# Level updates of the chunked triangular inverse: full-width products, a new PSUM bank assignment, and split waits between the tensor and vector engines

A Trainium2 kernel in raw Bass, reviewed for correctness before it was run.

## The reference

~~~python
import jax, jax.numpy as jnp
from jax import lax
import numpy as np
D_MODEL = 1024
BATCH = 1
SEQ = 256
DEPTH = 1
PLE_DIM = 256
HEAD_DIM = 64
FOX_HEADS = 8
RWKV_HEADS = 8
FOX_WIDTH = FOX_HEADS * HEAD_DIM
RWKV_WIDTH = RWKV_HEADS * HEAD_DIM
MIX_WIDTH = FOX_WIDTH + RWKV_WIDTH
Q_BLOCK = 128
DECAY_LORA = 64
ICLR_LORA = 64
GATE_LORA = 128
FOX_IN = 4 * FOX_WIDTH + FOX_HEADS
RWKV_IN = 3 * RWKV_WIDTH + DECAY_LORA + ICLR_LORA + GATE_LORA
IN_WIDTH = FOX_IN + RWKV_IN
FOX_SPLIT_IDX = (FOX_WIDTH, 2 * FOX_WIDTH, 3 * FOX_WIDTH, 4 * FOX_WIDTH)
RWKV_SPLIT_IDX = (RWKV_WIDTH, 2 * RWKV_WIDTH, 3 * RWKV_WIDTH,
                  3 * RWKV_WIDTH + DECAY_LORA, 3 * RWKV_WIDTH + DECAY_LORA + ICLR_LORA)
N_EXPERTS = 32
TOP_K = 4
EXPERT_FF = 1024
SWIGLU_LIMIT = 7.0
SWIGLU_ALPHA = 1.702
MOE_BLOCK = 256
NORM_EPS = 1e-6
GN_EPS = 64e-5
kernel_name = "fox_rwkv7_hybrid_moe_ple_block"
def rmsnorm(x, g):
    xf = x.astype(jnp.float32)
    y = xf * lax.rsqrt(jnp.mean(xf * xf, axis=-1, keepdims=True) + NORM_EPS)
    return (y * g.astype(jnp.float32)).astype(x.dtype)
def token_shift(z):
    return jnp.pad(z[:, :-1], ((0, 0), (1, 0), (0, 0)))
def fox_attention(q, k, v, log_f):
    B, S, H, Dh = q.shape
    nblk = S // Q_BLOCK
    c = jnp.cumsum(log_f, axis=1)
    c_keys = c.transpose(0, 2, 1)
    qb = q.reshape(B, nblk, Q_BLOCK, H, Dh).transpose(1, 0, 2, 3, 4)
    cb = c.reshape(B, nblk, Q_BLOCK, H).transpose(1, 0, 3, 2)
    kpos = jnp.arange(S)
    scale = HEAD_DIM ** -0.5
    def block(args):
        i, q_i, c_i = args
        s = jnp.einsum('bqhd,bkhd->bhqk', q_i, k, preferred_element_type=jnp.float32) * scale
        s = s + (c_i[..., :, None] - c_keys[..., None, :])
        qpos = i * Q_BLOCK + jnp.arange(Q_BLOCK)
        s = jnp.where(kpos[None, :] <= qpos[:, None], s, -jnp.inf)
        pr = jax.nn.softmax(s, axis=-1)
        return jnp.einsum('bhqk,bkhd->bqhd', pr.astype(v.dtype), v)
    out = lax.map(block, (jnp.arange(nblk), qb, cb))
    return out.transpose(1, 0, 2, 3, 4).reshape(B, S, H, Dh)
def rwkv7_recurrence(r, w, k, v, a, b):
    B, S, H, N = r.shape
    def step(state, inp):
        r_t, w_t, k_t, v_t, a_t, b_t = inp
        sa = jnp.einsum('bhvk,bhk->bhv', state, a_t)
        state = (state * w_t[:, :, None, :] + sa[..., None] * b_t[:, :, None, :]
                 + v_t[..., None] * k_t[:, :, None, :])
        return state, jnp.einsum('bhvk,bhk->bhv', state, r_t)
    xs = tuple(t.transpose(1, 0, 2, 3) for t in (r, w, k, v, a, b))
    _, y = lax.scan(step, jnp.zeros((B, H, N, N), jnp.float32), xs)
    return y.transpose(1, 0, 2, 3)
def rwkv7_time_mix(z_all, mu, w0, w2, a0, a2, g2, k_k, k_a, r_k, ln_w, ln_b):
    B, S, _ = z_all.shape
    f32 = jnp.float32
    z = (z_all + (token_shift(z_all) - z_all) * mu).astype(f32)
    r, k, v, zw, za, zg = jnp.split(z, RWKV_SPLIT_IDX, axis=-1)
    w_log = -jax.nn.softplus(-(w0.astype(f32) + jnp.tanh(zw) @ w2.astype(f32))) - 0.5
    decay = jnp.exp(-jnp.exp(w_log))
    a = jax.nn.sigmoid(a0.astype(f32) + za @ a2.astype(f32))
    g = jax.nn.sigmoid(zg) @ g2.astype(f32)
    heads = lambda t: t.reshape(B, S, RWKV_HEADS, HEAD_DIM)
    kk = heads(k * k_k.astype(f32))
    kk = kk / jnp.maximum(jnp.sqrt(jnp.sum(kk * kk, axis=-1, keepdims=True)), 1e-12)
    k = k * (1.0 + (a - 1.0) * k_a.astype(f32))
    rh, kh, vh, ah = heads(r), heads(k), heads(v), heads(a)
    y = rwkv7_recurrence(rh, heads(decay), kh, vh, -kk, kk * ah)
    mean = jnp.mean(y, axis=-1, keepdims=True)
    var = jnp.mean(jnp.square(y - mean), axis=-1, keepdims=True)
    y = ((y - mean) * lax.rsqrt(var + GN_EPS)).reshape(B, S, RWKV_WIDTH)
    y = y * ln_w.astype(f32) + ln_b.astype(f32)
    bonus = jnp.sum(rh * kh * r_k.astype(f32), axis=-1, keepdims=True) * vh
    y = (y + bonus.reshape(B, S, RWKV_WIDTH)) * g
    return y.astype(z_all.dtype)
def moe_ffn(h, w_router, b_router, w_gu, b_gu, w_down, b_down):
    B, S, D = h.shape
    xt = h.reshape(-1, D)
    N = xt.shape[0]
    NK = N * TOP_K
    logits = (xt @ w_router).astype(jnp.float32) + b_router.astype(jnp.float32)
    top_val, top_idx = lax.top_k(logits, TOP_K)
    gates = jax.nn.softmax(top_val, axis=-1)
    flat_e = top_idx.reshape(-1)
    flat_tok = jnp.arange(NK) // TOP_K
    order = jnp.argsort(flat_e)
    e_sorted, tok_sorted, g_sorted = flat_e[order], flat_tok[order], gates.reshape(-1)[order]
    counts = jnp.bincount(flat_e, length=N_EXPERTS)
    group_start = jnp.cumsum(counts) - counts
    padded = ((counts + MOE_BLOCK - 1) // MOE_BLOCK) * MOE_BLOCK
    pad_end = jnp.cumsum(padded)
    pad_start = pad_end - padded
    dest = pad_start[e_sorted] + (jnp.arange(NK) - group_start[e_sorted])
    n_blocks = -(-NK // MOE_BLOCK) + N_EXPERTS
    P = n_blocks * MOE_BLOCK
    pad_tok = jnp.full((P,), N, jnp.int32).at[dest].set(tok_sorted.astype(jnp.int32))
    pad_gate = jnp.zeros((P,), jnp.float32).at[dest].set(g_sorted)
    block_e = jnp.clip(jnp.searchsorted(pad_end, jnp.arange(n_blocks) * MOE_BLOCK, side='right'),
                       0, N_EXPERTS - 1)
    def expert_block(args):
        idx, gt, e = args
        xb = jnp.take(xt, idx, axis=0, mode='fill', fill_value=0)
        hh = (xb @ w_gu[e] + b_gu[e]).astype(jnp.float32)
        glu = jnp.minimum(hh[:, :EXPERT_FF], SWIGLU_LIMIT)
        lin = jnp.clip(hh[:, EXPERT_FF:], -SWIGLU_LIMIT, SWIGLU_LIMIT)
        act = (glu * jax.nn.sigmoid(SWIGLU_ALPHA * glu) * (lin + 1.0)).astype(xt.dtype)
        return (act @ w_down[e] + b_down[e]).astype(jnp.float32) * gt[:, None]
    y_pad = lax.map(expert_block, (pad_tok.reshape(n_blocks, MOE_BLOCK),
                                   pad_gate.reshape(n_blocks, MOE_BLOCK), block_e))
    out = jnp.zeros((N, D), jnp.float32).at[pad_tok].add(y_pad.reshape(P, D), mode='drop')
    return out.astype(h.dtype).reshape(B, S, D)
def setup_inputs(seed: int = 0) -> dict:
    key = jax.random.key(seed)
    ks = iter(jax.random.split(key, 40))
    L = DEPTH
    f32 = jnp.float32
    def nrm(shape, scale):
        return jax.random.normal(next(ks), shape, f32) * scale
    def gain(shape):
        return 1.0 + nrm(shape, 0.05)
    def unif(shape, lo, hi):
        return jax.random.uniform(next(ks), shape, f32, minval=lo, maxval=hi)
    return {
        "x": nrm((BATCH, SEQ, D_MODEL), 1.0),
        "p": nrm((DEPTH, BATCH, SEQ, PLE_DIM), 1.0),
        "mix_norm": gain((L, D_MODEL)),
        "w_in": nrm((L, D_MODEL, IN_WIDTH), D_MODEL ** -0.5),
        "fox_f_bias": unif((L, FOX_HEADS), 1.0, 5.0),
        "fox_q_norm": gain((L, HEAD_DIM)),
        "fox_k_norm": gain((L, HEAD_DIM)),
        "rwkv_mu": unif((L, RWKV_IN), 0.0, 1.0),
        "rwkv_w0": unif((L, RWKV_WIDTH), -6.5, -1.5),
        "rwkv_w2": nrm((L, DECAY_LORA, RWKV_WIDTH), 0.1),
        "rwkv_a0": nrm((L, RWKV_WIDTH), 0.1),
        "rwkv_a2": nrm((L, ICLR_LORA, RWKV_WIDTH), 0.1),
        "rwkv_g2": nrm((L, GATE_LORA, RWKV_WIDTH), GATE_LORA ** -0.5),
        "rwkv_k_k": 0.85 + nrm((L, RWKV_WIDTH), 0.02),
        "rwkv_k_a": 1.0 + nrm((L, RWKV_WIDTH), 0.02),
        "rwkv_r_k": nrm((L, RWKV_HEADS, HEAD_DIM), 0.1),
        "rwkv_ln_w": gain((L, RWKV_WIDTH)),
        "rwkv_ln_b": nrm((L, RWKV_WIDTH), 0.01),
        "w_out": nrm((L, MIX_WIDTH, D_MODEL), MIX_WIDTH ** -0.5),
        "moe_norm": gain((L, D_MODEL)),
        "w_router": nrm((L, D_MODEL, N_EXPERTS), D_MODEL ** -0.5),
        "b_router": nrm((L, N_EXPERTS), 0.01),
        "w_gu": nrm((L, N_EXPERTS, D_MODEL, 2 * EXPERT_FF), D_MODEL ** -0.5),
        "b_gu": nrm((L, N_EXPERTS, 2 * EXPERT_FF), 0.01),
        "w_down": nrm((L, N_EXPERTS, EXPERT_FF, D_MODEL), EXPERT_FF ** -0.5),
        "b_down": nrm((L, N_EXPERTS, D_MODEL), 0.01),
        "ple_norm": gain((L, D_MODEL)),
        "w_ple_gate": nrm((L, D_MODEL, D_MODEL), D_MODEL ** -0.5),
        "w_ple_proj": nrm((L, PLE_DIM, D_MODEL), PLE_DIM ** -0.5),
        "final_norm": gain((D_MODEL,)),
    }
def reference(x, p, mix_norm, w_in, fox_f_bias, fox_q_norm, fox_k_norm, rwkv_mu, rwkv_w0, rwkv_w2,
              rwkv_a0, rwkv_a2, rwkv_g2, rwkv_k_k, rwkv_k_a, rwkv_r_k, rwkv_ln_w, rwkv_ln_b, w_out,
              moe_norm, w_router, b_router, w_gu, b_gu, w_down, b_down, ple_norm, w_ple_gate,
              w_ple_proj, final_norm):
    B, S, _ = x.shape
    for i in range(DEPTH):
        h = rmsnorm(x, mix_norm[i])
        z = h @ w_in[i]
        z_fox, z_rwkv = z[..., :FOX_IN], z[..., FOX_IN:]
        fq, fk, fv, fog, ff = jnp.split(z_fox, FOX_SPLIT_IDX, axis=-1)
        hd = lambda t: t.reshape(B, S, FOX_HEADS, HEAD_DIM)
        q = rmsnorm(hd(fq), fox_q_norm[i])
        k = rmsnorm(hd(fk), fox_k_norm[i])
        log_f = jax.nn.log_sigmoid(ff.astype(jnp.float32) + fox_f_bias[i].astype(jnp.float32))
        fox_out = fox_attention(q, k, hd(fv), log_f).reshape(B, S, FOX_WIDTH) * jax.nn.sigmoid(fog)
        rwkv_out = rwkv7_time_mix(z_rwkv, rwkv_mu[i], rwkv_w0[i], rwkv_w2[i], rwkv_a0[i], rwkv_a2[i],
                                  rwkv_g2[i], rwkv_k_k[i], rwkv_k_a[i], rwkv_r_k[i],
                                  rwkv_ln_w[i], rwkv_ln_b[i])
        x = x + jnp.concatenate([fox_out, rwkv_out], axis=-1) @ w_out[i]
        x = x + moe_ffn(rmsnorm(x, moe_norm[i]), w_router[i], b_router[i], w_gu[i], b_gu[i],
                        w_down[i], b_down[i])
        gate = jax.nn.sigmoid(rmsnorm(x, ple_norm[i]) @ w_ple_gate[i])
        x = x + gate * (p[i] @ w_ple_proj[i])
    return rmsnorm(x, final_norm)
_drawn_inputs = setup_inputs
def setup_inputs(seed=0):
    import zlib
    import numpy as np
    out = dict(_drawn_inputs(seed))
    spreads = {}
    factors = {'fox_q_norm': 3.666,
     'fox_k_norm': 3.784,
     'rwkv_k_k': 2.892,
     'rwkv_ln_b': 4.426,
     'b_gu': 8.0,
     'b_down': 8.0,
     'ple_norm': 6.95}
    for name, (base, spread) in spreads.items():
        noise = np.random.default_rng([zlib.crc32(name.encode()), seed]).standard_normal(out[name].shape)
        drawn = base * np.exp(spread * noise) if base else spread * noise
        out[name] = __import__('jax').numpy.asarray(drawn.astype(out[name].dtype))
    for name, factor in factors.items():
        out[name] = (out[name] * factor).astype(out[name].dtype)
    return out
~~~

## The kernel before

This version passed the check below.

Parts that the change does not touch are left out, as marked.

~~~python
from contextlib import ExitStack
import concourse.bass as bass
from concourse import mybir
F32 = mybir.dt.float32
F16 = mybir.dt.float16
I32 = mybir.dt.int32
ALU = mybir.AluOpType
ACT = mybir.ActivationFunctionType
AX = mybir.AxisListType
P = 128
D = 1024
SEQ = 256
TB = SEQ // P
KD = D // P
PLE = 256
HD = 64
NHEAD = 8
NJ = NHEAD * HD // P
CH = 64
NC = SEQ // CH
NE = 32
TOPK = 4
FF = 1024
KF = FF // P
LIMIT = 7.0
SALPHA = 1.702
EPS = 1e-6
GN_EPS = 64e-5
DECAY = 0.6065306597126334
SLOTS = 64
NCH = SEQ // SLOTS
NITEM = NE + SEQ * TOPK // SLOTS
IW = NITEM + 1
NSLOT = 6
PW = 512
FAR = 1000.0
PLACE = (8, 9, 0, 1, 2, 10, 3, 6, 11, 7, 4, 5, 12, 13, 14)
NEXTRA = 3
NHALF = 7
PAD = -3.0e38
FOXW, RW0 = NHEAD * HD, 4 * NHEAD * HD + NHEAD
ZP = [(RW0 + 3 * FOXW, 256), (RW0 + FOXW, PW), (RW0, PW), (RW0 + 2 * FOXW, PW),
      (0, PW), (FOXW, PW), (3 * FOXW, PW), (2 * FOXW, PW)]
Z_PIECE = [0] * 2 + [1] * 4 + [2] * 4 + [3] * 4 + [4] * 4 + [5] * 4 + [6] * 4
NZ = len(Z_PIECE)
N_SHIFT = 14
Z_DONE = [2, 6, 10, 14, 18, 22, 26, NZ + 3]
# ... lines 48 to 53 left out
CONST, NCONST = layout([("blk", P), ("inclT", CH), ("strictT", CH), ("m0", CH)]
                       + [(f"m{k}T", CH) for k in range(6)]
                       + [("eye", CH), ("causal", P), ("reset", SEQ), ("tri", P), ("ones", SEQ),
                          ("iota_s", 2 * SLOTS), ("delta", NHEAD), ("iota_i", IW), ("thr", 1), ("fold", NE), ("fold8", NHEAD), ("eval", P),
                          ("far", P)])
PARAM, NPARAM = layout([("mix", KD), ("moe", KD), ("ple", KD), ("mu", N_SHIFT), ("w0", NJ), ("a0", NJ), ("k_k", NJ),
                        ("k_a", NJ), ("r_k", NJ), ("ln_w", NJ), ("ln_b", NJ), ("qn", 1), ("kn", 1), ("fb", 1), ("ident", P)])
NPAIR = NHEAD // 2
LEVELS = range(1, 6)
ASIDE = ("zh", "qsq", "ffa", "fc", "qn", "kn", "ffe", "qexp", "kexp", "fg")
MIX_ORDER = [("z", 18), ("z", 19), ("ma", 0), ("z", 20), ("aa", 0), ("z", 21), ("z", 22),
# ... lines 65 to 72 left out
PE_STEPS = ([f"hT{k}" for k in range(KD)] + ["z0", "z1"] + [f"z{n}" for n in range(2, 7)] + ["uwua"]
# ... lines 74 to 77 left out
ON_VECTOR = {"ma": ["at"], "aa": ["aa", "mq1", "cen"], "qsq": ["qsq"], "ffa": ["ffabs"], "fc": ["fc"],
             "qn": ["qn", "ksqf"], "kn": ["kn"]}
ON_SCALAR = {"qss": ["qln"], "kss": ["kln"], "qexp": ["qrs"], "kexp": ["krs"],
             "ff": ["ffh"], "ffe": ["ffe", "ffl"], "fg": ["fg"]}
mixv, mixa = [], []
for kind, n in MIX_ORDER:
# ... lines 84 to 87 left out
    elif kind == "q":
        mixv += [f"mq{n + 1}"] * (n < 5) + {3: ["mks"], 5: ["mki"]}.get(n, [])
        mixa += [f"q{n}"] + {1: ["kp"], 2: ["vp"], 4: ["bp"]}.get(n, [])
    elif kind in ("t", "tt"):
        mixv += [f"t{n}"] * (kind == "t") + [f"tt{n}"]
# ... lines 93 to 106 left out
DVE_STEPS = (["init", "hn0", "hn1"] + [f"hT{k}" for k in range(0, KD, 2)]
# ... lines 108 to 111 left out
ACT_STEPS = (["ssq0", "rstd0", "ssq1", "rstd1"] + [f"hT{k}" for k in range(1, KD, 2)]
# ... lines 113 to 115 left out
def fox_rwkv7_moe_ple(nc, t, out):
    with ExitStack() as ctx:
        def sb(name, shape, dt=F32):
            return ctx.enter_context(nc.sbuf_tensor(name, shape, dt))
        def sem(name):
            return ctx.enter_context(nc.semaphore(name))
        PS = ctx.enter_context(nc.psum_tensor("PS", [P, 8, 512], F32))
        PSF = PS[:, :, :].rearrange("p b n -> p (b n)")
# ... lines 124 to 128 left out
        B = sb("B", [P, 15, D])
        FG = sb("FG", [P, NJ, SEQ])
        FV = sb("FV", [P, TB, FOXW])
        rz = sb("rz", [P, 4, SEQ + 4])
        LZ = sb("LZ", [P, 2, SEQ])
        lora = sb("lora", [P, 2 * FOXW])
        wff = sb("wff", [P, KD, NHEAD])
        wr = sb("wr", [P, KD, NE])
        brt = sb("brt", [P, NE])
        S = sb("S", [P, 2, NJ * HD])
        XU = sb("XU", [P, 2, NJ * HD])
        WC = sb("WC", [P, NJ * NC])
        col = sb("col", [P, 32])
        epsc = sb("epsc", [P, 4])
        stash = sb("stash", [P, 9 * PW])
        EI = sb("EI", [1, 64], I32)
        RI = sb("RI", [P, IW, TB])
        GI = sb("GI", [P, IW, TB])
        bT = FG[:, 0:2, :].rearrange("p a b -> p (a b)")
        def c_(name):
            return con[:, CONST[name][0]:CONST[name][1]]
        def p_(name, i=0):
            a = PARAM[name][0] + i
            return prm[:, a:a + 1]
        ident = prm[:, PARAM["ident"][0]:PARAM["ident"][1]]
        def flat(i):
            return B[:, PLACE[i], :]
        def b4(i):
            return flat(i).rearrange("p (j t) -> p j t", j=NJ)
        def b16(i):
            return flat(i).rearrange("p (g c) -> p g c", g=NJ * NC)
        def q_at(k):
            return 13 if k < 5 else 4
        def level_half(i, k, bit):
            return b16(i).rearrange("p g (a s b) -> p g a s b", s=2, b=1 << k)[:, :, :, bit, :]
        def bank(b, w=512):
            return PS[:, b, 0:w]
        def banks16(b):
            return PSF[:, b * 512:b * 512 + 1024].rearrange("p (g c) -> p g c", g=16)
        def two(b):
            return PSF[:, b * 512:b * 512 + 1024]
        xs = xq[:, :].rearrange("p (b d) -> p b d", b=TB)
        QT = xq[:, 0:D].rearrange("p (j t) -> p j t", j=NJ)
        KT = xq[:, D:2 * D].rearrange("p (j t) -> p j t", j=NJ)
        scale_x = [B[:, PLACE[b], 0:P] for b in range(TB)]
        AR = B[:, PLACE[10]:PLACE[10] + 2, :].rearrange("p a n -> p (a n)").rearrange("p (g s c) -> p g s c", g=16, s=2)
        rzf = rz[:, :, :].rearrange("p a b -> p (a b)")[:, 0:1024]
        att = [a[:, 0:768].rearrange("p (h n) -> p h n", h=2) for a in (rzf, lora)]
        attT = flat(1)[:, 0:768]
        mixT = hT
        PP = B[:, 12, :].rearrange("p (b n) -> p b n", b=TB)
        extra = [B[:, 4 * a:4 * a + 4, :].rearrange("p a n -> p (a n)") for a in range(NEXTRA)]
        h2T = B[:, 12:14, :].rearrange("p a n -> p (a n)").rearrange("p (k t) -> p k t", k=KD)
        wgate = ring[:, 3:5, :]
        gfin = ring[:, 5, 0:D]
        gate, junk = ring[:, 0, 0:2 * D], ring[:, 1, :]
        wproj0 = hT[:, :, :].rearrange("p a b -> p (a b)")[:, 0:2 * PW].rearrange("p (k n) -> p k n", k=2)
        wproj1 = B[:, 13, 0:PW], B[:, 13, PW:2 * PW]
        centre = XU[:, 0, 0:CH]
        pTt = XU[:, :, :].rearrange("p a n -> p (a n)").rearrange("p (k t) -> p k t", k=2)
        ht2 = hT[:, :, :].rearrange("p a b -> p (a b)")
        dead = CONST["blk"][0]
        bdn = con[:, dead:dead + PW]
        early = (B[:, 13, 0:PW], B[:, 13, PW:2 * PW], LZ[:, :, :].rearrange("p a b -> p (a b)"),
                 con[:, dead + PW:dead + 2 * PW], FG[:, 2:4, :].rearrange("p a b -> p (a b)"), stash[:, 8 * PW:9 * PW])
        kept = stash[:, 0:8 * PW]
        NEARLY, KEPT_ITEM = len(early), 17
# ... lines 196 to 202 left out
        PM = rzf[:, 0:TB * SLOTS].rearrange("p (b t) -> p b t", b=TB)
        PG = rzf[:, 128:128 + 2 * TB * SLOTS].rearrange("p (b t) -> p b t", b=TB)
        GTs = rzf[:, 512:768]
        LT = [rzf[:, 512 + b * P:512 + (b + 1) * P] for b in range(TB)]
        OHB = rzf[:, 768:768 + SLOTS]
        ysb = B[:, 14, 0:512]
        Xg = B[:, 14, 512:1024]
        LG = S[:, 1, 0:72].rearrange("p (b e) -> p b e", b=TB)
        LGR = S[:, 1, 72:144].rearrange("p (b e) -> p b e", b=TB)
        TOP = S[:, 1, 144:160].rearrange("p (b n) -> p b n", b=TB)
        CK = LZ[:, :, :].rearrange("p a b -> p (a b)")[:, 0:3 * P]
        SCORES = (6, 0, 6, 0)
        STATE_X, STATE_U, STATE_D, STATE_Y = (4 * 512 + SEQ * n for n in (0, 1, 0, 2))
        R = S[:, 0, :].rearrange("p (s e) -> p s e", e=NE)
        RR = aT.rearrange("p (s e) -> p s e", e=NE)
        RRT, GRT = lora[:, 0:SEQ], lora[:, SEQ:2 * SEQ]
        SEL4 = lora[:, 2 * SEQ:3 * SEQ].rearrange("p (b n) -> p b n", b=TB)
        OH = lora[:, 768:768 + IW]
        EF = lora[:, 848:848 + IW]
# ... lines 222 to 268 left out
        TPE_STEPS = ["s0", "s1", "pl1", "t00", "t01", "t10", "gate0", "t11", "gate1", "gate2", "gate3", "gate4"]
        TDVE_STEPS = ["x300", "x301", "hT00", "x310", "x311", "hT10", "half0", "half1",
                      "gp0", "x40", "gp1", "x41", "part0", "out00", "out01", "gp2", "x42", "gp3", "x43", "gain10", "sum1", "part1",
                      "gp4", "x44", "sq4", "out11"]
        TACT_STEPS = ["hT01", "sq00", "sq01", "ln0", "rstd0", "hT11", "sq10", "sq11", "ln1", "rstd1", "gate0", "sq0",
# ... lines 274 to 285 left out
        def _(sp):
# ... lines 287 to 362 left out
            EARLY = 4
# ... lines 364 to 423 left out
        def _(pe):
# ... lines 425 to 483 left out
            fin(mm, "uwua")
            for n in range(7, 10):
                z(n)
            pe.wait_ge(s_act, act_at["swaa"])
            for j in range(NJ):
                mm = pe.matmul(PS[:, 4 + j // 2, (j % 2) * SEQ:(j % 2 + 1) * SEQ],
                               lora[:, FOXW + j * P:FOXW + (j + 1) * P], LZ[:, 1, :], start=True, stop=True)
            fin(mm, "g")
            pe.wait_ge(s_dve, dve_at["ksq"])
            pe.wait_ge(s_in, 16)
            sums(6, b4(7), "ssk")
            def half(h2):
                return slice(64 * h2, 64 * h2 + 64)
            def per_head(*products, n=CH):
                for g in range(16):
                    for b0, lhs, rhs, turned in products:
                        for h2 in range(2):
                            f = PSF[half(h2 ^ turned), b0 * 512 + g * n:b0 * 512 + (g + 1) * n]
                            mm = pe.matmul(f, lhs(half(h2), g), rhs(half(h2), g), start=True, stop=True)
                return mm
            def eye(rows, g):
                return prm[rows, PARAM["ident"][0] + rows.start:PARAM["ident"][0] + rows.stop]
            def centred(rows, g):
                return centre[rows, :]
            def blocks(i):
                return lambda rows, g: b16(i)[rows, g, :]
            for n in range(10, 18):
                z(n)
            pe.wait_ge(s_dve, dve_at["bprod"])
            pe.wait_ge(s_act, act_at["nk"])
            sums(6, b4(7), "bn")
            def columns(i, k, bit):
                return lambda rows, g: level_half(i, k, bit)[rows, g]
            def ar(s):
                return lambda rows, g: AR[rows, g, s, :]
            def masked(rows, g):
                return lora[rows, g * CH:(g + 1) * CH]
            def matrices(kind):
                if kind == "ma":
                    pe.wait_ge(s_act, act_at["g"])
                    pe.wait_ge(s_dve, dve_at["tildes"])
                    fin(per_head((4, blocks(4), ar(0), 1), (6, blocks(4), ar(1), 0)), "ma0")
                elif kind == "aa":
                    pe.wait_ge(s_dve, dve_at["at"])
                    fin(per_head((4, ar(0), blocks(4), 1), (6, blocks(4), ar(0), 0)), "aa0")
                elif kind == "ff":
                    pe.wait_ge(s_act, act_at[f"z{NZ}"])
                    fin(pe.matmul(PS[0:NHEAD, z_bank(NZ), SEQ:2 * SEQ], c_("fold8"), ff4, start=True, stop=True), "ff0")
                elif kind == "qss":
                    pe.wait_ge(s_dve, dve_at["qsq"])
                    pe.wait_ge(s_act, act_at["z21"])
                    sums(0, rzf.rearrange("p (j t) -> p j t", j=NJ), "qss0")
                elif kind == "kss":
                    pe.wait_ge(s_dve, dve_at["ksqf"])
                    pe.wait_ge(s_dve, dve_at["mks"])
                    sums(2, rzf.rearrange("p (j t) -> p j t", j=NJ), "kss0")
            def level(kind, k):
                if kind == "q":
                    pe.wait_ge(s_dve, dve_at[f"mq{k}"])
                    if k > 1:
                        pe.wait_ge(s_dve, dve_at[f"tt{k - 1}"])
                    beside = ()
                    if k == 1:
                        beside = ((4, blocks(1), eye, 0),)
                    elif k == 2:
                        pe.wait_ge(s_act, act_at["ffh"])
                        pe.wait_ge(s_dve, dve_at["cen"])
                        beside = ((2, blocks(2), centred, 0),)
                    elif k == 3:
                        pe.wait_ge(s_act, act_at["vp"])
                        beside = ((2, blocks(1), ar(0), 0),)
                    elif k == 4:
                        pe.wait_ge(s_act, act_at["kp"])
                        beside = ((4, blocks(4), eye, 0),)
                    elif k == 5:
                        pe.wait_ge(s_act, act_at[f"z{NZ - 1}"])
                        beside = ((0, blocks(1), ar(1), 0),)
                    fin(per_head((6, masked, blocks(8), 1), *beside), f"q{k}")
                elif kind == "t":
                    pe.wait_ge(s_act, act_at[f"q{k}"])
                    fin(per_head((6, blocks(14), columns(q_at(k), k, 0), 1), (7, blocks(q_at(k)), columns(14, k, 1), 0), n=CH // 2), f"t{k}")
                else:
                    pe.wait_ge(s_act, act_at[f"q{k}"])
                    fin(per_head((7, blocks(q_at(k)), columns(14, k, 1), 0), n=CH // 2), f"tt{k}")
            def heads(kind, j):
                both = [(2 * j + h2, slice(64 * h2, 64 * h2 + 64)) for h2 in range(2)]
                if kind == "sc":
                    b0 = SCORES[j]
                    if j == 0:
                        pe.wait_ge(s_dve, dve_at["fc"])
                        pe.wait_ge(s_dve, dve_at["kn"])
                        pe.wait_ge(s_act, act_at["q5"])
                    elif j == 1:
                        pe.wait_ge(s_dve, dve_at["mki"])
                    for h2, (h, rows) in enumerate(both):
                        r = slice(rows.start, rows.start + 8)
                        a = CONST["delta"][0] + h
                        pe.matmul(PS[:, b0 + h2, 0:3 * P], con[r, a:a + 1].to_broadcast([8, P]), CK[r, :],
                                  start=True, stop=False, skip_group_check=True)
                    for b in range(TB):
                        for h2, (h, rows) in enumerate(both):
                            n = (b + 1) * P
                            mm = pe.matmul(PS[:, b0 + h2, b * P:b * P + n], QT[rows, j, b * P:(b + 1) * P], KT[rows, j, 0:n],
                                           start=False, stop=True, skip_group_check=True)
                elif kind == "pt":
                    pe.wait_ge(s_dve, dve_at[f"pr{j}"])
                    if j == 0:
                        pe.wait_ge(s_act, act_at[f"z{NZ + 1}"])
                        pe.wait_ge(s_act, act_at[f"z{NZ + 2}"])
                    else:
                        pe.wait_ge(s_dve, dve_at[f"o{j - 1}"])
                    for h2 in range(2):
                        for i in range(3):
                            a = 3 * h2 + i
                            mm = pe.transpose(PSF[:, 1024 + a * P:1024 + (a + 1) * P], att[j % 2][:, h2, i * P:(i + 1) * P], ident)
# ... lines 599 to 606 left out
            def state(kind, c):
# ... lines 608 to 616 left out
                def blk_(i):
                    return lambda rows, g, j: b16(i)[rows, g, :]
                def of(x, s):
                    return lambda rows, g, j: x[rows, s, j * 64:(j + 1) * 64]
                def ar_(s):
                    return lambda rows, g, j: AR[rows, g, s, :]
                if kind == "x":
                    if c == 0:
                        pe.wait_ge(s_dve, dve_at[f"tt{max(LEVELS)}"])
                        pe.wait_ge(s_act, act_at["bp"])
                    else:
                        pe.wait_ge(s_dve, dve_at[f"s{c - 1}"])
# ... lines 629 to 808 left out
            def half_of(T):
                return lambda k: T[:, k % 4 * P + k // 4 * SLOTS:k % 4 * P + k // 4 * SLOTS + SLOTS]
            x_of, act_of = half_of(xT), half_of(aT)
            def item(i, odd, first=False, last=False, kept_item=False, behind=False):
# ... lines 813 to 917 left out
        def _(act):
# ... lines 919 to 975 left out
            act.wait_ge(s_dve, dve_at["kmax"])
            link(act.activation(flat(7), flat(7), ACT.Ln, scale=2.0 ** 30))
            fin(act.activation(flat(7), flat(7), ACT.Exp, scale=-0.5, bias=epsc[:, 2:3]), "nk")
            act.wait_ge(s_dve, dve_at["scan"])
            act.activation(flat(3), flat(3), ACT.Exp, scale=-DECAY)
            act.activation(flat(9), flat(8), ACT.Exp, scale=-DECAY)
            fin(act.activation(flat(8), flat(8), ACT.Exp, scale=DECAY), "exps")
            pe_done("g")
            fin(act.activation(flat(5), two(4), ACT.Copy), "g")
            for n in range(10, 18):
                z(n)
# ... lines 987 to 989 left out
            for kind, n in MIX_ORDER:
# ... lines 991 to 1005 left out
                elif kind in ("qss", "kss"):
                    pe_done(f"{kind}0")
                    fin(act.activation(rzf, two(0 if kind == "qss" else 2), ACT.Ln, bias=eps, scale=1.0 / HD), f"{kind[0]}ln")
                elif kind in ("qexp", "kexp"):
                    act.preload_act_table_set("exp_and_others")
                    act.wait_ge(s_act, act_at[f"{kind[0]}ln"])
                    fin(act.activation(rzf, rzf, ACT.Exp, scale=-0.5), f"{kind[0]}rs")
                elif kind == "q":
                    pe_done(f"q{n}")
                    fin(act.activation(flat(q_at(n)), two(6), ACT.Copy), f"q{n}")
                    if n == 1:
                        fin(act.activation(flat(7), two(4), ACT.Copy), "kp")
                    elif n == 2:
                        fin(act.activation(flat(3), two(2), ACT.Copy), "vp")
                    elif n == 4:
                        fin(act.activation(flat(6), two(4), ACT.Copy), "bp")
                elif kind == "sc":
                    act.wait_ge(s_dve, dve_at[f"mx{n}"])
# ... lines 1024 to 1038 left out
                elif kind == "y":
                    pe_done(f"y{n}")
                    fin(act.activation(b4(8)[:, :, n * CH:(n + 1) * CH],
                                       PSF[:, STATE_Y:STATE_Y + SEQ].rearrange("p (j t) -> p j t", j=NJ), ACT.Copy), f"y{n}")
            act.preload_act_table_set("natural_log_exp_and_others")
            pe_done("var")
            fin(rsqrt(flat(1), two(6), epsc[:, 1:2]), "gsd")
            def squares_x(b, q):
                act.wait_ge(s_dve, dve_at[f"xo{b}{q}"])
# ... lines 1048 to 1154 left out
        def _(v):
# ... lines 1156 to 1169 left out
            def bc(name, g=16):
                return c_(name).unsqueeze(1).to_broadcast([P, g, CH])
            v.memset(epsc[:, 0:1], EPS)
            v.memset(epsc[:, 1:2], GN_EPS)
# ... lines 1174 to 1183 left out
            def shift(n):
# ... lines 1185 to 1187 left out
                fin(v.scalar_tensor_tensor(out=dst, in0=dst, scalar=p_("mu", n), in1=rz[:, n % 4, 1:SEQ + 1],
                                           op0=ALU.mult, op1=ALU.add), f"sh{n}")
            for n in range(6):
                shift(n)
            for j in range(NJ):
                ins = v.tensor_scalar(b4(6)[:, j, :], b4(1)[:, j, :], p_("k_k", j), None, ALU.mult)
            link(ins)
            fin(tt(flat(7), flat(6), flat(6), ALU.mult), "ksq")
            act_done("swaa")
            v.wait_ge(s_in, 16)
            for j in range(NJ):
                ins = v.tensor_tensor_scan(b4(8)[:, j, :], c_("reset"), b4(3)[:, j, :], 0.0, ALU.mult, ALU.add)
            link(ins)
            fin(tt(flat(3), flat(8), flat(3), ALU.subtract), "scan")
            for n in range(6, 10):
                shift(n)
            pe_done("ssk")
            fin(v.tensor_scalar(flat(7), two(6), 1e-24, None, ALU.max), "kmax")
            act_done("nk")
            fin(tt(flat(6), flat(6), flat(7), ALU.mult), "kk")
            for j in range(NJ):
                ins = v.tensor_scalar(b4(10)[:, j, :], b4(4)[:, j, :], -1.0, p_("k_a", j), ALU.add, ALU.mult)
            link(ins)
            link(v.scalar_tensor_tensor(out=flat(1), in0=flat(10), scalar=1.0, in1=flat(1),
                                        op0=ALU.add, op1=ALU.mult))
            for j in range(NJ):
                ins = v.scalar_tensor_tensor(out=b4(7)[:, j, :], in0=b4(0)[:, j, :], scalar=p_("r_k", j),
                                             in1=b4(1)[:, j, :], op0=ALU.mult, op1=ALU.mult)
            fin(ins, "bprod")
            for n in range(10, 14):
                shift(n)
            act_done("exps")
            tt(AR[:, :, 1, :], b16(0), b16(9), ALU.mult)
            v.scalar_tensor_tensor(out=AR[:, :, 0, :], in0=b16(6), scalar=-1.0, in1=b16(3),
                                   op0=ALU.mult, op1=ALU.mult)
            v.tensor_copy(WC[:, :].unsqueeze(2), b16(9)[:, :, CH - 1:CH])
            tt(flat(1), flat(1), flat(8), ALU.mult)
            link(tt(flat(4), flat(4), flat(6), ALU.mult))
            link(tt(flat(4), flat(4), flat(8), ALU.mult))
            pe_done("bn")
            fin(tt(flat(0), two(6), flat(2), ALU.mult), "tildes")
            def blocks4():
                return PSF[:, 2048:4096].rearrange("p (g s c) -> p g s c", g=16, s=2)
            def normalise(off, name, scale, step):
                link(tt(xq[:, off:off + D], xq[:, off:off + D], rzf, ALU.mult))
                fin(v.tensor_scalar(xq[:, off:off + D], xq[:, off:off + D], p_(name), scale, ALU.mult, ALU.mult), step)
            def mask_level(k):
                if k > 1:
                    pe_done(f"q{k - 1}")
                fin(tt(lora[:, :].rearrange("p (g c) -> p g c", g=16), b16(9), bc(f"m{k}T"), ALU.mult), f"mq{k}")
            def update(i, k, bit, b):
                part = level_half(i, k, bit)
                return tt(part, bank(b).rearrange("p (g a b) -> p g a b", g=16, b=1 << k), part, ALU.add)
            for kind, n in MIX_ORDER:
                if kind == "ffa":
                    act_done("ffh")
                    link(v.tensor_scalar(tmp8[:, 1, :], tmp8[:, 0, :], -1.0, None, ALU.mult))
                    link(tt(tmp8[:, 1, :], tmp8[:, 0, :], tmp8[:, 1, :], ALU.max))
                    fin(v.tensor_scalar(tmp8[:, 2, :], tmp8[:, 0, :], 0.0, None, ALU.min), "ffabs")
                elif kind == "qsq":
                    act_done("z17")
                    fin(tt(rzf, xq[:, 0:D], xq[:, 0:D], ALU.mult), "qsq")
                elif kind == "fc":
                    act_done("ffl")
                    link(tt(tmp8[:, 0, :], tmp8[:, 1, :], tmp8[:, 2, :], ALU.subtract))
                    link(v.tensor_tensor_scan(CK[0:8, P:3 * P], c_("ones")[0:8, :], tmp8[:, 0, :], 0.0, ALU.mult, ALU.add))
                    link(v.tensor_copy(CK[0:8, 0:P], CK[0:8, P:2 * P]))
                    fin(v.tensor_copy(CK[64:72, :], CK[0:8, :]), "fc")
                elif kind == "qn":
                    act_done("qrs")
                    normalise(0, "qn", HD ** -0.5, "qn")
                    fin(tt(rzf, xq[:, D:2 * D], xq[:, D:2 * D], ALU.mult), "ksqf")
                elif kind == "kn":
                    act_done("krs")
                    normalise(D, "kn", 1.0, "kn")
                elif kind == "ma":
                    pe_done("ma0")
                    tt(b16(9), banks16(4), bc("strictT"), ALU.mult)
                    fin(tt(b16(12), banks16(6), bc("inclT"), ALU.mult), "at")
                elif kind == "aa":
                    pe_done("aa0")
                    tt(b16(8), banks16(4), bc("m0"), ALU.mult)
                    link(tt(b16(14), banks16(6), bc("m0T"), ALU.mult))
                    tt(b16(8), b16(8), bc("eye"), ALU.add)
                    fin(tt(b16(14), b16(14), bc("eye"), ALU.add), "aa")
                    mask_level(1)
                    fin(v.tensor_scalar(centre, c_("eye"), 1.0 / HD, None, ALU.subtract), "cen")
                elif kind == "q":
                    if n < 5:
                        mask_level(n + 1)
                    if n == 3:
                        fin(tt(b16(2), banks16(2), bc("strictT"), ALU.mult), "mks")
                    elif n == 5:
                        pe_done("q5")
                        fin(tt(b16(13), banks16(0), bc("inclT"), ALU.mult), "mki")
                elif kind in ("t", "tt"):
                    pe_done(f"{kind}{n}")
                    if kind == "t":
                        fin(update(8, n, 0, 6), f"t{n}")
                    fin(update(14, n, 1, 7), f"tt{n}")
                elif kind == "sc":
                    pe_done(f"sc{n}")
                    b0, m = SCORES[n], 16 * (n % 2)
                    both = PS[:, b0:b0 + 2, 0:3 * P]
                    diagonal = both.rearrange("p h (s n) -> p h s n", s=3)[:, :, 0:3:2, :]
                    link(tt(diagonal, diagonal, c_("causal").unsqueeze(1).unsqueeze(1).to_broadcast([P, 2, 2, P]), ALU.add))
                    v.tensor_reduce(col[:, m:m + 2], both[:, :, 0:P], AX.X, ALU.max, negate=True)
                    fin(v.tensor_reduce(col[:, m + 2:m + 4], both[:, :, P:3 * P], AX.X, ALU.max, negate=True), f"mx{n}")
                elif kind == "pt":
                    act_done(f"p{n}")
                    a, u = att[n % 2], 16 * (n % 2) + 4
                    link(v.reciprocal(col[:, u:u + 4], col[:, u:u + 4]))
                    tt(a[:, :, 0:P], a[:, :, 0:P], col[:, u:u + 2].unsqueeze(2).to_broadcast([P, 2, P]), ALU.mult)
                    fin(tt(a[:, :, P:3 * P], a[:, :, P:3 * P], col[:, u + 2:u + 4].unsqueeze(2).to_broadcast([P, 2, 2 * P]),
                           ALU.mult), f"pr{n}")
                elif kind == "o":
                    pe_done(f"o{n}")
                    act_done("fg")
                    fin(v.scalar_tensor_tensor(out=mixT[:, n, :], in0=FG[:, n, :], scalar=1.0, in1=PS[:, 3, SEQ:2 * SEQ],
                                               op0=ALU.add, op1=ALU.mult), f"o{n}")
                elif kind == "u":
                    pe_done(f"u{n}")
                    fin(v.tensor_copy(XU[:, 1, :], PSF[:, STATE_U:STATE_U + SEQ]), f"u{n}")
                elif kind == "d":
                    pe_done(f"d{n}")
                    if n:
                        pe_done(f"y{n - 1}")
                    link(tt(S[:, (n + 1) % 2, :], PSF[:, STATE_D:STATE_D + SEQ], S[:, n % 2, :], ALU.add))
                    nxt = S[:, (n + 1) % 2, :].rearrange("p (j n) -> p j n", j=NJ)
                    w = WC[:, :].rearrange("p (j c) -> p j c", j=NJ)[:, :, n:n + 1].to_broadcast([P, NJ, HD])
                    fin(tt(nxt, nxt, w, ALU.mult), f"s{n}")
# ... lines 1319 to 1322 left out
            act_done(f"y{NC - 1}")
            fin(tt(flat(1), flat(8), flat(8), ALU.mult), "vsq")
            act_done("gsd")
            link(tt(flat(8), flat(8), flat(1), ALU.mult))
            for j in range(NJ):
                ins = v.tensor_scalar(b4(8)[:, j, :], b4(8)[:, j, :], p_("ln_w", j), p_("ln_b", j), ALU.mult, ALU.add)
            link(ins)
            link(tt(flat(8), flat(8), flat(0), ALU.add))
            fin(tt(mixT[:, NJ:2 * NJ, :], b4(8), b4(5), ALU.mult), "mix")
            v.wait_ge(s_x2, 16)
            def add_mix(b, q):
                pe_done(f"xo{b}{q}")
                dst = xs[:, b, q * 512:(q + 1) * 512]
                fin(tt(dst, bank(2 * q + b), dst, ALU.add), f"xo{b}{q}")
            def turned(b, q):
                pe_done(f"T{b}{q}")
                fin(v.tensor_copy(h2T[:, 4 * q:4 * q + 4, b * P:(b + 1) * P],
                                  bank(4 + 2 * b + q).rearrange("p (k t) -> p k t", k=4)), f"T{b}{q}")
            def half_mean(b):
                act_done(f"sq{b}0")
                fin(v.tensor_scalar(col[:, 6 + b:7 + b], col[:, 2 * b:2 * b + 1], 1.0 / D, EPS, ALU.mult, ALU.add), f"half{b}")
            SEL, EX, RT = R[:, 2:4, :], R[:, 4:6, :], R[:, 6:8, :]
            def choose(b):
                act_done(f"rx{b}")
                pe_done(f"lg{b}")
                link(v.scalar_tensor_tensor(out=LG[:, b, 0:NE], in0=PS[:, b, P:P + NE], scalar=col[:, 4 + b:5 + b], in1=brt[:, :],
                                            op0=ALU.mult, op1=ALU.add))
                link(v.max(TOP[:, b, :], LG[:, b, 0:NE]))
                link(v.memset(TOP[:, b, TOPK:8], PAD))
# ... lines 1352 to 1386 left out
            fin(v.scalar_tensor_tensor(out=RT, in0=PS[:, 4, 0:2 * NE].rearrange("p (b e) -> p b e", b=TB), scalar=FAR,
                                       in1=SEL, op0=ALU.add, op1=ALU.mult), "rt")
            for b in range(TB):
                ins = v.tensor_scalar(PM[:, b, :], c_("iota_s")[:, 0:SLOTS], RT[:, b, 0:1], col[:, 4 + b:5 + b],
# ... lines 1391 to 1395 left out
            link(tt(EX, EX, SEL, ALU.mult))
            link(v.tensor_reduce(col[:, 14:16], EX, AX.X, ALU.add))
            link(v.reciprocal(col[:, 16:18], col[:, 14:16]))
            for b in range(TB):
# ... lines 1400 to 1407 left out
            for b in range(TB):
                ins = tt(RR[:, 4 * b:4 * b + 4, :], RT[:, b, :].unsqueeze(1).to_broadcast([P, NCH, NE]),
                         c_("far").rearrange("p (c e) -> p c e", c=NCH), ALU.add)
            fin(ins, "rr")
            gathered_turned(1)
# ... lines 1413 to 1417 left out
            def overflow_one_hot():
                pe_done("pos")
                link(v.tensor_copy(col[:, 21:22], PS[:, 0, 0:1]))
                link(v.tensor_scalar(OH, c_("iota_i"), col[:, 21:22], col[:, 20:21], ALU.is_equal, ALU.mult))
                fin(v.tensor_reduce(col[:, 21:22], OH[:, 0:IW - 1].rearrange("p (n two) -> p n two", two=2)[:, :, 0],
                                    AX.X, ALU.add), "oh")
            def overflow_tables():
                pe_done("ei")
# ... lines 1426 to 1428 left out
                v.tensor_copy(EI[0:1, 0:NITEM + 1], PS[0:1, 1, 0:NITEM + 1])
                v.tensor_scalar(EI[0:1, NITEM + 1:NITEM + 2], PS[0:1, 1, NITEM + 1:NITEM + 2], 2.0, -1.0, ALU.mult, ALU.add)
                fin(v.tensor_scalar(EI[0:1, NITEM + 2:NITEM + 3], PS[0:1, 1, NITEM + 1:NITEM + 2], -2.0, None, ALU.add),
                    "tabs")
            def item(i, first=False, last=False):
# ... lines 1434 to 1453 left out
                v.wait_ge(s_vl, i + (base + 1))
                v.scalar_tensor_tensor(out=e_act, in0=e_l, scalar=1.0, in1=e_s, op0=ALU.add, op1=ALU.mult)\
                    .then_inc(s_eact, 1)
                v.wait_ge(s_gtp, i + 1)
# ... lines 1458 to 1472 left out
            def add_experts(b, q):
                v.wait_ge(s_tpe, tpe_at[f"s{b}"])
                dst = xs[:, b, q * PW:(q + 1) * PW]
                fin_t(tt(dst, bank(2 * q + b), dst, ALU.add), f"x3{b}{q}")
            def last_turned(b):
                v.wait_ge(s_tpe, tpe_at[f"t{b}0"])
# ... lines 1479 to 1487 left out
            for b in range(TB):
                v.wait_ge(s_tact, tact_at[f"sq{b}0"])
                fin_t(v.tensor_scalar(col[:, 12 + b:13 + b], col[:, 2 * b:2 * b + 1], 1.0 / D, EPS, ALU.mult, ALU.add), f"half{b}")
            def gated(g, b, c0, c1):
                sig = gate[:, b * D + c0:b * D + c1]
# ... lines 1493 to 1495 left out
                fin_t(tt(sig, p, sig, ALU.mult), f"gp{g}")
                fin_t(tt(xs[:, b, c0:c1], xs[:, b, c0:c1], sig, ALU.add), f"x4{g}")
            def apply_gain(b, q, name):
                dst = xs[:, b, q * PW:(q + 1) * PW]
# ... lines 1500 to 1506 left out
            v.wait_ge(s_tact, tact_at["sq0"])
            fin_t(v.tensor_scalar(col[:, 18:19], col[:, 20:21], 1.0 / D, EPS, ALU.mult, ALU.add), "part0")
            v.wait_ge(s_gf, 16)
            v.wait_ge(s_tact, tact_at["rstdA"])
# ... lines 1511 to 1516 left out
            v.wait_ge(s_tact, tact_at["sq3"])
            fin_t(tt(col[:, 19:20], col[:, 22:23], col[:, 23:24], ALU.add), "sum1")
            fin_t(v.tensor_scalar(col[:, 19:20], col[:, 19:20], 1.0 / D, EPS, ALU.mult, ALU.add), "part1")
            gated(4, 1, 768, 1024)
            last = xs[:, 1, 768:1024]
# ... lines 1522 to 1525 left out
def constants(np):
# ... lines 1527 to 1529 left out
    p, f = np.arange(P)[:, None], np.arange(P)[None, :]
    s, t = (p % CH), np.arange(CH)[None, :]
    put("blk", p // HD == f // HD)
    put("inclT", s <= t)
# ... lines 1534 to 1538 left out
    put("causal", np.where(f <= p, 0.0, -1e30))
    put("reset", np.broadcast_to(np.arange(SEQ)[None, :] % CH != 0, (P, SEQ)))
    put("tri", p < f)
    put("ones", 1.0)
# ... lines 1543 to 1553 left out
def kernel(**inputs):
# ... lines 1555 to 1566 left out
    R_, K_, V_, L_ = mu[0:512], mu[512:1024], mu[1024:1536], mu[1536:1792]
    prm = np.zeros((P, NPARAM), np.float32)
    for name, w in [("mix", cols(a["mix_norm"][0])), ("moe", cols(a["moe_norm"][0])), ("ple", cols(a["ple_norm"][0])),
# ... lines 1570 to 1573 left out
                    ("qn", np.tile(a["fox_q_norm"][0], 2)[:, None]), ("kn", np.tile(a["fox_k_norm"][0], 2)[:, None])]:
# ... lines 1575 to 1595 left out
    for name, w in host.items():
        w = np.ascontiguousarray(w)
        arrays[f"in_{name}"] = w
        t[name] = nc.dram_tensor(f"in_{name}", w.shape, mybir.dt.from_np(w.dtype), kind="ExternalInput").ap()
    out = nc.dram_tensor("out_0", (SEQ, D), F32, kind="ExternalOutput").ap()
# ... lines 1601 to 1604 left out
~~~

## The change

The RWKV chunk solve builds an inverse T (`flat(8)`) and its transpose (`flat(14)`) by doubling: each level adds T·M·T for that level's masked block. The change computes both products over all 64 columns instead of the half that can be non-zero, so the vector engine adds two contiguous 1024-wide regions. T's product goes to banks 6–7 and the transpose's product to banks 4–5. The next level's `q` product can then start as soon as T is updated, while the transpose update still runs.

~~~diff
--- before.py
+++ after.py
@@ -158,10 +158,8 @@
         def b16(i):
             return flat(i).rearrange("p (g c) -> p g c", g=NJ * NC)
         def q_at(k):
             return 13 if k < 5 else 4
-        def level_half(i, k, bit):
-            return b16(i).rearrange("p g (a s b) -> p g a s b", s=2, b=1 << k)[:, :, :, bit, :]
         def bank(b, w=512):
             return PS[:, b, 0:w]
         def banks16(b):
             return PSF[:, b * 512:b * 512 + 1024].rearrange("p (g c) -> p g c", g=16)
@@ -511,10 +509,8 @@
                 z(n)
             pe.wait_ge(s_dve, dve_at["bprod"])
             pe.wait_ge(s_act, act_at["nk"])
             sums(6, b4(7), "bn")
-            def columns(i, k, bit):
-                return lambda rows, g: level_half(i, k, bit)[rows, g]
             def ar(s):
                 return lambda rows, g: AR[rows, g, s, :]
             def masked(rows, g):
                 return lora[rows, g * CH:(g + 1) * CH]
@@ -540,9 +536,9 @@
             def level(kind, k):
                 if kind == "q":
                     pe.wait_ge(s_dve, dve_at[f"mq{k}"])
                     if k > 1:
-                        pe.wait_ge(s_dve, dve_at[f"tt{k - 1}"])
+                        pe.wait_ge(s_dve, dve_at[f"t{k - 1}"])
                     beside = ()
                     if k == 1:
                         beside = ((4, blocks(1), eye, 0),)
                     elif k == 2:
@@ -553,19 +549,27 @@
                         pe.wait_ge(s_act, act_at["vp"])
                         beside = ((2, blocks(1), ar(0), 0),)
                     elif k == 4:
                         pe.wait_ge(s_act, act_at["kp"])
+                        pe.wait_ge(s_dve, dve_at["tt3"])
                         beside = ((4, blocks(4), eye, 0),)
                     elif k == 5:
                         pe.wait_ge(s_act, act_at[f"z{NZ - 1}"])
                         beside = ((0, blocks(1), ar(1), 0),)
                     fin(per_head((6, masked, blocks(8), 1), *beside), f"q{k}")
                 elif kind == "t":
                     pe.wait_ge(s_act, act_at[f"q{k}"])
-                    fin(per_head((6, blocks(14), columns(q_at(k), k, 0), 1), (7, blocks(q_at(k)), columns(14, k, 1), 0), n=CH // 2), f"t{k}")
+                    if k > 1:
+                        pe.wait_ge(s_dve, dve_at[f"tt{k - 1}"])
+                    else:
+                        pe.wait_ge(s_act, act_at["kp"])
+                    if k == 4:
+                        pe.wait_ge(s_act, act_at["bp"])
+                    fin(per_head((6, blocks(14), blocks(q_at(k)), 1), (4, blocks(q_at(k)), blocks(14), 0)), f"t{k}")
                 else:
                     pe.wait_ge(s_act, act_at[f"q{k}"])
-                    fin(per_head((7, blocks(q_at(k)), columns(14, k, 1), 0), n=CH // 2), f"tt{k}")
+                    pe.wait_ge(s_dve, dve_at[f"tt{k - 1}"])
+                    fin(per_head((4, blocks(q_at(k)), blocks(14), 0)), f"tt{k}")
             def heads(kind, j):
                 both = [(2 * j + h2, slice(64 * h2, 64 * h2 + 64)) for h2 in range(2)]
                 if kind == "sc":
                     b0 = SCORES[j]
@@ -1234,11 +1238,8 @@
             def mask_level(k):
                 if k > 1:
                     pe_done(f"q{k - 1}")
                 fin(tt(lora[:, :].rearrange("p (g c) -> p g c", g=16), b16(9), bc(f"m{k}T"), ALU.mult), f"mq{k}")
-            def update(i, k, bit, b):
-                part = level_half(i, k, bit)
-                return tt(part, bank(b).rearrange("p (g a b) -> p g a b", g=16, b=1 << k), part, ALU.add)
             for kind, n in MIX_ORDER:
                 if kind == "ffa":
                     act_done("ffh")
                     link(v.tensor_scalar(tmp8[:, 1, :], tmp8[:, 0, :], -1.0, None, ALU.mult))
@@ -1282,10 +1283,10 @@
                         fin(tt(b16(13), banks16(0), bc("inclT"), ALU.mult), "mki")
                 elif kind in ("t", "tt"):
                     pe_done(f"{kind}{n}")
                     if kind == "t":
-                        fin(update(8, n, 0, 6), f"t{n}")
-                    fin(update(14, n, 1, 7), f"tt{n}")
+                        fin(tt(flat(8), two(6), flat(8), ALU.add), f"t{n}")
+                    fin(tt(flat(14), two(4), flat(14), ALU.add), f"tt{n}")
                 elif kind == "sc":
                     pe_done(f"sc{n}")
                     b0, m = SCORES[n], 16 * (n % 2)
                     both = PS[:, b0:b0 + 2, 0:3 * P]
~~~

## The check

The check is the build for the chip, then a run in the instruction-level simulator with its race detector on. The run must end, and the outputs must be finite and agree with the reference within bounds. The ways it can end:

A. it passes
B. a data race: two accesses to the same memory (SBUF, PSUM or DRAM) that nothing orders, a PSUM bank conflict among them
C. a semaphore race: a wait that different increments can meet, or an increment or clear that is not ordered with a wait and can change what the wait sees
D. deadlock or hang: instructions wait on each other for ever, whether the build finds the cycle, the simulator stops, or the run times out
E. NaN or inf turns up in an output or on the way
F. wrong values: finite, but they differ from the reference by more than the check allows
G. a read of memory that was never written or still holds another tile's data, or an access out of bounds
H. the build refuses the kernel: no space, an operand or instruction that the hardware rules do not allow, or a check of the builder such as low-precision accumulation
I. the chip stops the program with an error

## The review, before the run

**Algebra of the full-width product.** `q` is M_k·T. M_k has rows with bit k set and columns with bit k clear. T is block diagonal in 2^k blocks before level k. So `q` is zero in the columns that `columns(.., k, 0)` used to skip, and T·M·T adds exact zeros there. The transpose product `blocks(q)`ᵀ·`blocks(14)` is likewise zero in the columns with bit k clear. This needs the `m{k}T` masks to be confined to one 2^(k+1) block. The `put` lines are not shown, but `m0` and `m0T` are already used at full width in step `aa`, and the k family carries the same name. The turned flags stay 1 and 0, so `flat(8)` stays turned and `flat(14)` unturned.

**Shapes.** With `n=CH`, 16 groups of 64 fill 1024 columns, which is two banks on both partition halves. `two(6)` and `two(4)` are therefore fully written before they are read. `tt(flat(8), two(6), flat(8), ALU.add)` has one PSUM input and equal shapes.

**Banks 6–7, in order:**
- `q{k}` is written, and ACT copies it out.
- `t{k}` waits `act_at[f"q{k}"]` before overwriting.
- DVE step `t{k}` reads, and `q{k+1}` waits `dve_at[f"t{k}"]`.
- After `q5`, `tt5` no longer touches these banks. `sc0` needs only `act_at["q5"]`, which it has; DVE's `t4` read was already waited for at `q5`.

**Banks 4–5, in order:**
- `q1` writes `kp`; `t1` waits `act_at["kp"]`.
- `t2` and `t3` wait `tt1` and `tt2`.
- `q4` writes the `bp` product after the new `dve_at["tt3"]` wait.
- `t4` waits `tt3` and `bp`.
- `tt5` waits `tt4`.
- The state products (`STATE_X`, `STATE_U`, `STATE_D`, `STATE_Y` lie in banks 4 and 5) begin with `x0`, which waits `tt5` and `bp`.

**Projections in banks 4–5.** `z_bank` is not shown. Before the change `q4` waited only `kp` for these banks, and `x0` waits only `tt5` and `bp` in the visible lines. A projection landing there would already have raced, and the waits around banks 0–3 fit projections living in those.

**SBUF under the weaker wait.** `q{k+1}` may now run beside DVE `tt{k}`, which writes `flat(14)`, i.e. `B[:, 14]`. `q` reads `lora`, `flat(8)` (`B[:, 11]`), blocks 1, 2 and 4, `AR` (`B[:, 4:6]`), `centre` and the identity. None overlaps. `mq{k+1}` is issued at DVE's `q{k}` step, before `t{k}`, so the mask is ready and its overwrite follows `pe_done(f"q{k}")`. `flat(13)` is rewritten by ACT only after `q{k+1}`, which follows `t{k}` on PE.

**DVE reading its own earlier writes.** `t{k}` rereads `flat(8)`: `pe_done(t{k})` follows PE's wait on `t{k-1}`. `tt{k}` rereads `flat(14)`: PE's `t{k}` waited `tt{k-1}`. For level 5 the added `tt{k - 1}` wait supplies that edge.

**Bank conflicts.** While DVE reads 4–5 for `tt{k}`, PE writes 6–7 for `q{k+1}`. The side products go to 2–3 (k=2, 3), 0–1 (k=5) and 4–5 (k=4, guarded by `tt3`). ACT's `kp` and `bp` reads never overlap a DVE read of 4–5. The Trainium skill's PSUM page separates engines by bank and quadrant; every pair here uses different banks or is ordered. Within PE, each bank half receives the same row tile in all the `q`, `t` and `tt` products.

**Counts and deadlock.** Step lists and `fin` order are unchanged: `t{n}` then `tt{n}`. Every new wait names an earlier step: `kp` and `bp` directly follow their `q` copy on ACT, and `tt3` needs only PE `t3`, which precedes `q4`. No cycle appears.

**Accumulation flags.** Each product is a single `start=True, stop=True` matmul, so clearing a bank's bits loses nothing.

**Removed helpers.** `level_half`, `columns` and `update` have no remaining use in the visible code.

The least trusted place is the reuse of banks 4–5 around `q4`, `t4` and `x0`, because the projection banks and the full `MIX_ORDER` are not shown. The visible waits close it.

Chances: A 92, B 3, C 0.5, D 1, E 0.5, F 2, G 0.5, H 0.5, I 0.

Forecast: A.

## The result

The version passed the check. It also gave the right result on a Trainium2 chip.

## An earlier try

An earlier version of this change failed with a data race:

~~~text
PsumBankConflict: PSUM bank conflict (core 0): PE WRITE(PS) and the earlier DVE READ(PS) both use PSUM bank 4, partitions 0-31, and nothing orders them: the earlier instruction is DVE instruction #96 and engine PE is only synchronized with DVE instructions through #95. Two engines may not access one 2048-byte PSUM bank within the same 32-partition quadrant at the same time, reads included and whether or not their bytes overlap (here partitions 0-127 on DVE and 0-63 on PE): the bank is one single-ported RAM per partition and the hardware does not arbitrate. On trn2 the NEFF runs to completion and NRT reports TRAINIUM_NC_ERROR_TYPE_PSUM_COLLISION (NRT_EXEC_COMPLETED_WITH_ERR, code 1004), a colliding read can return corrupted data and a colliding Activation or DVE write is mostly dropped; measured for every pairing of a PE write, an Activation read or write and a DVE read or write in one block, clean across quadrants and across banks. Order the two with a semaphore wait, or put them on different banks. (neuron-cc's scheduler fences such pairs, in a pass concourse does not run; Tile serializes the accesses to each PSUM bank.)
[cut]
~~~

From that version to this one:

~~~diff
--- before.py
+++ after.py
@@ -544,29 +544,32 @@
                     elif k == 2:
                         pe.wait_ge(s_act, act_at["ffh"])
                         pe.wait_ge(s_dve, dve_at["cen"])
                         beside = ((2, blocks(2), centred, 0),)
                     elif k == 3:
                         pe.wait_ge(s_act, act_at["vp"])
                         beside = ((2, blocks(1), ar(0), 0),)
                     elif k == 4:
                         pe.wait_ge(s_act, act_at["kp"])
+                        pe.wait_ge(s_dve, dve_at["tt3"])
                         beside = ((4, blocks(4), eye, 0),)
                     elif k == 5:
                         pe.wait_ge(s_act, act_at[f"z{NZ - 1}"])
                         beside = ((0, blocks(1), ar(1), 0),)
                     fin(per_head((6, masked, blocks(8), 1), *beside), f"q{k}")
                 elif kind == "t":
                     pe.wait_ge(s_act, act_at[f"q{k}"])
                     if k > 1:
                         pe.wait_ge(s_dve, dve_at[f"tt{k - 1}"])
                     else:
                         pe.wait_ge(s_act, act_at["kp"])
+                    if k == 4:
+                        pe.wait_ge(s_act, act_at["bp"])
                     fin(per_head((6, blocks(14), blocks(q_at(k)), 1), (4, blocks(q_at(k)), blocks(14), 0)), f"t{k}")
                 else:
                     pe.wait_ge(s_act, act_at[f"q{k}"])
                     pe.wait_ge(s_dve, dve_at[f"tt{k - 1}"])
                     fin(per_head((4, blocks(q_at(k)), blocks(14), 0)), f"tt{k}")
             def heads(kind, j):
                 both = [(2 * j + h2, slice(64 * h2, 64 * h2 + 64)) for h2 in range(2)]
                 if kind == "sc":
                     b0 = SCORES[j]
~~~

## Which parts matter

Each of these was run through the same check:

- the change without its part at lines 544 to 544 (from `pe.wait_ge(s_dve, dve_at[f"tt{k - 1}"])`) of the kernel before: passed the check
- the change without its part at lines 557 to 557 (from `beside = ((4, blocks(4), eye, 0),)`) of the kernel before: failed with a data race ("PsumBankConflict: PSUM bank conflict (core 0): PE WRITE(PS) and the earlier DVE READ(PS) both use PSUM bank 4, partitions 0-31, and nothing orders them: the earlier instruction is DVE instruction #96 and engine PE is only synchronized with DVE instructions through #95. Two engines may not access one 2048-byte PSUM bank within the same 32-partition quadrant at the same time, reads included and whether or not their bytes overlap (here partitions 0-127 on DVE and 0-63 on PE): the bank is one single-ported RAM per partition and the hardware does not arbitrat")

## Why

Full width is not what makes this change delicate. The delicate part is that the transpose product now lives in banks 4–5, which side products also use, while the wait before each `q{k}` with k > 1 was weakened from `tt{k-1}` to `t{k-1}`.

**q4 into banks 4–5.** At k=4 the `q` pass also carries `beside = ((4, blocks(4), eye, 0),)`. That writes banks 4–5, which DVE reads for `tt3` through `tt(flat(14), two(4), flat(14), ALU.add)`. DVE does `t3` first and `tt3` next, so `dve_at[f"t{k - 1}"]` stops one instruction short. The added `pe.wait_ge(s_dve, dve_at["tt3"])` supplies the missing order.

The runs decide this one. Leaving that line out gives `PsumBankConflict` on bank 4, with the earlier DVE read at #96 and PE "only synchronized with DVE instructions through #95". The earlier try, which also lacked the line, failed with the same message. Its PE range of partitions 0–63 fits the first head half of the side product.

**t4 into banks 4–5.** On ACT, `bp` is copied from `two(4)` after the `q4` copy, so `act_at["q4"]` does not cover it. `pe.wait_ge(s_act, act_at["bp"])` keeps `t4` from overwriting the banks during that read. The earlier try lacked this line too, but the reported conflict is the DVE one. Leaving out only the `bp` wait was not run; by the lines shown it would leave a PE write against an ACT read, unless a step of the left-out order lies between them and orders them.

**t1 into banks 4–5.** `kp` follows the `q1` copy in the same way, and the `else` branch waits `act_at["kp"]`. The earlier try already had this wait, and its removal was not run.

**The wait moved from q to t.** `q{k}` reads `flat(8)` and the mask in `lora`, and writes banks 6–7. DVE is finished with `flat(8)` and banks 6–7 once `t{k-1}` is done. Apart from the side product of `q4`, `flat(14)` and banks 4–5 are first needed at the product step of level k: `t{k}` waits `tt{k - 1}`, and the `tt` branch has the same wait. Putting the old wait before `q` back passed. So the weaker wait is not needed for correctness, and the passing version shows it is enough together with the added waits.

**Hand-over to the state products.** `STATE_X`, `STATE_U` and `STATE_D` lie in bank 4 and `STATE_Y` in bank 5. The first of them, at c=0, waits `tt{max(LEVELS)}` and `bp`, so DVE's last read of banks 4–5 comes first.

**Values.** With the full-width products the outputs agree with the reference in the simulator and were right on the chip. That fits the argument that the formerly skipped columns add zeros. The mask definitions `m{k}T` are among the lines left out, so this is inferred from the results.

The evidence does not settle how much time the change saves, or whether each added wait other than `tt3` is individually necessary.

## On a chip

The chip run here returned the right result, but one good run would not by itself prove the ordering: the skill's PSUM page says the banks are not arbitrated and that colliding reads can be wrong near the edge of an overlap even without an error. The ordering therefore rests on the race detector and on the waits in the code, and no run shown measures the speed.

## The review in hindsight

The forecast of A was right. The deciding step was listing banks 4–5 as a timeline, and in it "`q4` writes the `bp` product after the new `dve_at["tt3"]` wait." That is the exact edge whose removal produced the conflict. The next entry, "`t4` waits `tt3` and `bp`", closed the ACT read, which the runs do not test on its own. The review also named the right least-trusted place, the reuse of these banks around `q4`, `t4` and `x0`.

Two steps are thin. The claim that a projection in banks 4–5 "would already have raced" goes further than the printed lines, because `t{k}` waited `act_at[f"q{k}"]` before the change too, which would have covered any earlier ACT copy. Also, the timeline begins with "`q1` writes `kp`" and does not say what orders that write after DVE's read of bank 4 in step `aa`. The code does: `mask_level(1)` comes after `aa` on DVE, and `q1` waits `mq1`.

## What to carry to other kernels

When a product moves to another PSUM bank, list every other user of that bank in time order, including side products issued only on certain trips, and find the wait between each neighbouring pair. When a wait is weakened to an earlier step of the same engine, check what the instructions between the old and new step still read and write: here one DVE instruction made the difference. The conflict is by bank and quadrant, reads included, so disjoint bytes within one bank and quadrant do not help.
